# A change to a kernel

A Trainium2 kernel in raw Bass for eight cores. Each change is traced through the code before it is run; then its result is given, and at the end why.

## The reference

~~~python
import math
import jax, jax.numpy as jnp
from jax import lax
import numpy as np
D_MODEL = 1024
BATCH = 8
SEQ = 4096
DEPTH = 1
DA_HEADS = 4
DA_V_DIM = D_MODEL // (2 * DA_HEADS)
DA_HEAD_DIM = DA_V_DIM // 2
A_QK = DA_HEADS * 2 * DA_HEAD_DIM
A_V = DA_HEADS * DA_V_DIM
Q_BLOCK = 128
GLA_HEADS = 4
GLA_DV = D_MODEL // (2 * GLA_HEADS)
GLA_DK = GLA_DV // 2
B_QK = GLA_HEADS * GLA_DK
B_V = GLA_HEADS * GLA_DV
GLA_GATE_RANK = 16
GLA_TAU = 16.0
GLA_CHUNK = 64
RMS_EPS = 1e-6
SPLITS = (A_QK, A_QK, A_V, A_V,
          B_QK, B_QK, B_V, B_V, GLA_GATE_RANK,
          D_MODEL, D_MODEL)
D_IN = sum(SPLITS)
kernel_name = 'hybrid_diffattn_gla_gated_merge'
def rms_norm(x, g):
    xf = x.astype(jnp.float32)
    y = xf * lax.rsqrt(jnp.mean(xf * xf, axis=-1, keepdims=True) + RMS_EPS)
    return (y * g.astype(jnp.float32)).astype(x.dtype)
def diff_attention(q, k, v, lam, slopes):
    B, H, _, S, DH = q.shape
    nb = S // Q_BLOCK
    scale = DH ** -0.5
    qb = q.reshape(B, H, 2, nb, Q_BLOCK, DH).transpose(3, 0, 1, 2, 4, 5)
    kpos = jnp.arange(S)
    def block(args):
        qi, i = args
        s = jnp.einsum('bhmqd,bhmkd->bhmqk', qi, k).astype(jnp.float32) * scale
        qpos = i * Q_BLOCK + jnp.arange(Q_BLOCK)
        dist = (qpos[:, None] - kpos[None, :]).astype(jnp.float32)
        bias = -slopes[:, None, None, None] * dist
        s = jnp.where(dist >= 0, s + bias, -jnp.inf)
        p = jax.nn.softmax(s, axis=-1)
        pd = p[:, :, 0] - lam * p[:, :, 1]
        return jnp.einsum('bhqk,bhkd->bhqd', pd.astype(v.dtype), v)
    o = lax.map(block, (qb, jnp.arange(nb)))
    return o.transpose(1, 0, 3, 2, 4).reshape(B, S, H, v.shape[-1])
def gla_chunked(q, k, v, glog):
    B, H, S, DK = q.shape
    DV = v.shape[-1]
    n = S // GLA_CHUNK
    def to_chunks(t):
        return t.reshape(B, H, n, GLA_CHUNK, t.shape[-1]).transpose(2, 0, 1, 3, 4)
    tri = jnp.tril(jnp.ones((GLA_CHUNK, GLA_CHUNK), dtype=bool))
    def step(state, inp):
        qc, kc, vc, gc = inp
        b = jnp.cumsum(gc, axis=-2)
        o_inter = jnp.einsum('bhtk,bhkv->bhtv', qc * jnp.exp(b), state)
        rel = jnp.where(tri[:, :, None], b[:, :, :, None, :] - b[:, :, None, :, :], -jnp.inf)
        a = jnp.einsum('bhtk,bhsk,bhtsk->bhts', qc, kc, jnp.exp(rel))
        o_intra = jnp.einsum('bhts,bhsv->bhtv', a, vc)
        b_last = b[:, :, -1:, :]
        state = (jnp.exp(b_last[:, :, 0, :, None]) * state
                 + jnp.einsum('bhsk,bhsv->bhkv', kc * jnp.exp(b_last - b), vc))
        return state, o_inter + o_intra
    s0 = jnp.zeros((B, H, DK, DV), jnp.float32)
    _, o = lax.scan(step, s0, (to_chunks(q), to_chunks(k), to_chunks(v), to_chunks(glog)))
    return o.transpose(1, 0, 3, 2, 4).reshape(B, S, H, DV)
def hybrid_layer(x, g_pre, w_in, lam_q1, lam_k1, lam_q2, lam_k2, g_sub_a,
                 w_alpha, b_alpha, g_sub_b, w_up_a, w_up_b, w_out, g_post, layer_idx):
    B, S, _ = x.shape
    f32 = jnp.float32
    h = rms_norm(x, g_pre)
    proj = h @ w_in
    idx = np.cumsum(np.array(SPLITS))[:-1].tolist()
    qa, ka, va, za, qb, kb, vb, zb, lr, gate_a, gate_b = jnp.split(proj, idx, axis=-1)
    lam_init = 0.8 - 0.6 * math.exp(-0.3 * layer_idx)
    lam = (jnp.exp(jnp.sum(lam_q1.astype(f32) * lam_k1.astype(f32)))
           - jnp.exp(jnp.sum(lam_q2.astype(f32) * lam_k2.astype(f32))) + lam_init)
    slopes = jnp.exp2(-8.0 * jnp.arange(1, DA_HEADS + 1, dtype=f32) / DA_HEADS)
    qa = qa.reshape(B, S, DA_HEADS, 2, DA_HEAD_DIM).transpose(0, 2, 3, 1, 4)
    ka = ka.reshape(B, S, DA_HEADS, 2, DA_HEAD_DIM).transpose(0, 2, 3, 1, 4)
    va = va.reshape(B, S, DA_HEADS, DA_V_DIM).transpose(0, 2, 1, 3)
    oa = diff_attention(qa, ka, va, lam, slopes)
    oa = rms_norm(oa, g_sub_a) * (1.0 - lam_init)
    ya = (oa.reshape(B, S, A_V) * jax.nn.silu(za)) @ w_up_a
    glog = jax.nn.log_sigmoid((lr @ w_alpha + b_alpha).astype(f32)) / GLA_TAU
    qb = qb.reshape(B, S, GLA_HEADS, GLA_DK).transpose(0, 2, 1, 3).astype(f32) * (GLA_DK ** -0.5)
    kb = kb.reshape(B, S, GLA_HEADS, GLA_DK).transpose(0, 2, 1, 3).astype(f32)
    vb = vb.reshape(B, S, GLA_HEADS, GLA_DV).transpose(0, 2, 1, 3).astype(f32)
    glog = glog.reshape(B, S, GLA_HEADS, GLA_DK).transpose(0, 2, 1, 3)
    ob = gla_chunked(qb, kb, vb, glog).astype(x.dtype)
    ob = rms_norm(ob, g_sub_b)
    yb = (ob.reshape(B, S, B_V) * jax.nn.silu(zb)) @ w_up_b
    y = jax.nn.sigmoid(gate_a) * ya + jax.nn.sigmoid(gate_b) * yb
    return x + rms_norm(y @ w_out, g_post)
def setup_inputs(seed: int = 0) -> dict:
    key = jax.random.key(seed)
    ks = jax.random.split(key, 16)
    L = DEPTH
    nrm = jax.random.normal
    f32 = jnp.float32
    return {
        'x': nrm(ks[0], (BATCH, SEQ, D_MODEL), f32),
        'g_pre': 1.0 + 0.05 * nrm(ks[1], (L, D_MODEL), f32),
        'w_in': nrm(ks[2], (L, D_MODEL, D_IN), f32) * D_MODEL ** -0.5,
        'lam_q1': 0.1 * nrm(ks[3], (L, DA_HEAD_DIM), f32),
        'lam_k1': 0.1 * nrm(ks[4], (L, DA_HEAD_DIM), f32),
        'lam_q2': 0.1 * nrm(ks[5], (L, DA_HEAD_DIM), f32),
        'lam_k2': 0.1 * nrm(ks[6], (L, DA_HEAD_DIM), f32),
        'g_sub_a': 1.0 + 0.05 * nrm(ks[7], (L, DA_V_DIM), f32),
        'w_alpha': nrm(ks[8], (L, GLA_GATE_RANK, B_QK), f32) * GLA_GATE_RANK ** -0.5,
        'b_alpha': 0.1 * nrm(ks[9], (L, B_QK), f32),
        'g_sub_b': 1.0 + 0.05 * nrm(ks[10], (L, GLA_DV), f32),
        'w_up_a': nrm(ks[11], (L, A_V, D_MODEL), f32) * A_V ** -0.5,
        'w_up_b': nrm(ks[12], (L, B_V, D_MODEL), f32) * B_V ** -0.5,
        'w_out': nrm(ks[13], (L, D_MODEL, D_MODEL), f32) * D_MODEL ** -0.5,
        'g_post': 1.0 + 0.05 * nrm(ks[14], (L, D_MODEL), f32),
    }
def reference(x, g_pre, w_in, lam_q1, lam_k1, lam_q2, lam_k2, g_sub_a, w_alpha, b_alpha,
              g_sub_b, w_up_a, w_up_b, w_out, g_post):
    for i in range(DEPTH):
        x = hybrid_layer(x, g_pre[i], w_in[i], lam_q1[i], lam_k1[i], lam_q2[i], lam_k2[i],
                         g_sub_a[i], w_alpha[i], b_alpha[i], g_sub_b[i], w_up_a[i], w_up_b[i],
                         w_out[i], g_post[i], i)
    return x
~~~

## The kernel

This version passes the check below. Parts that the changes do not touch are left out, as marked.

~~~python
import math
from contextlib import ExitStack
import numpy as np
import ml_dtypes
import concourse.bass as bass
import concourse.mybir as mybir
from concourse.bass_utils import run_bass_kernel_spmd
F32 = mybir.dt.float32
BF16 = mybir.dt.bfloat16
AF = mybir.ActivationFunctionType
ALU = mybir.AluOpType
AX = mybir.AxisListType
S = 4096
D = 1024
T = 512
NT = S // T
DIN = 5648
EPS = 1e-6
LAM_INIT = 0.8 - 0.6 * math.exp(-0.3 * 0)
SLOPES = [2.0 ** (-8.0 * (h + 1) / 4) for h in range(4)]
C_QA, C_KA, C_VA, C_ZA, C_QB, C_KB, C_VB, C_ZB, C_LR, C_GA, C_GB = 0, 512, 1024, 1536, 2048, 2304, 2560, 3072, 3584, 3600, 4624
NEG = -30000.0
NPIECE = 7
PCOL = 2048
ENGS = ("pe", "act", "dve", "pool", "sp")
class _Op:
    __slots__ = ("eng", "fn", "deps", "is_dma", "sem", "val", "needs_inc", "seq", "know")
    def __init__(self, eng, fn, is_dma):
        self.eng = eng
        self.fn = fn
        self.deps = []
        self.is_dma = is_dma
        self.sem = None
        self.val = 0
        self.needs_inc = is_dma
        self.seq = 0
        self.know = None
class _Prog:
    def __init__(self, same_eng_sync=("act", "dve", "pool")):
        self.ops = []
        self.last_writer = {}
        self.readers = {}
        self.same_eng_sync = set(same_eng_sync)
        self.dma_slots = []
    def op(self, eng, fn, reads=(), writes=(), dma=None):
        o = _Op(eng, fn, dma is not None)
        deps = {}
        for k in reads:
            w = self.last_writer.get(k)
            if w is not None:
                deps[id(w)] = w
        for k in writes:
            w = self.last_writer.get(k)
            if w is not None:
                deps[id(w)] = w
            for r in self.readers.get(k, ()):
                deps[id(r)] = r
        o.deps = list(deps.values())
        for k in reads:
            self.readers.setdefault(k, []).append(o)
        for k in writes:
            self.last_writer[k] = o
            self.readers[k] = []
        if dma is not None:
            o.sem = dma
            if dma not in self.dma_slots:
                self.dma_slots.append(dma)
        o.seq = len(self.ops)
        self.ops.append(o)
        return o
    def emit(self, block_engines, sems):
        ops = self.ops
        for o in ops:
            for d in o.deps:
                if d.is_dma:
                    continue
                if d.eng != o.eng or (d.eng in self.same_eng_sync):
                    d.needs_inc = True
        cnt = {e: 0 for e in ENGS}
        dcnt = {}
# ... lines 81 to 91 left out
        held = {e: {} for e in ENGS}
        todo = {}
        for o in ops:
            mine = held[o.eng]
            need = {}
            for d in o.deps:
                if (not d.is_dma) and d.eng == o.eng and o.eng not in same:
                    continue
                if d.val > need.get(d.sem, (0, None))[0]:
                    need[d.sem] = (d.val, d)
            waits = []
            for s, (v, d) in sorted(need.items(), key=lambda kv: -kv[1][1].seq):
# ... lines 104 to 107 left out
                for s2, v2 in d.know.items():
                    if mine.get(s2, 0) < v2:
                        mine[s2] = v2
            todo[id(o)] = waits[::-1]
            o.know = dict(mine)
        def make(eng_name):
            my_ops = [o for o in ops if o.eng == eng_name]
            def body(e):
                for o in my_ops:
                    waits = todo[id(o)]
                    on_ins = waits[-1:] if eng_name != "pe" else []
                    for s, v in waits[:len(waits) - len(on_ins)]:
                        e.wait_ge(sems[s], v)
                    ins = o.fn(e)
                    for s, v in on_ins:
                        if ins is None:
                            e.wait_ge(sems[s], v)
                        else:
                            ins.wait_op(sems[s], v, "sem-ge")
                    if o.needs_inc and ins is not None:
                        ins.then_inc(sems[o.sem], 16 if o.is_dma else 1)
            return body
        for eng_name, deco in block_engines.items():
            deco(make(eng_name))
def _build(ntiles=NT):
    nc = bass.Bass("TRN2", target_bir_lowering=False)
    def din(name, shape, dt=F32):
        return nc.dram_tensor(name, shape, dt, kind="ExternalInput").ap()
# ... lines 136 to 143 left out
    gpost_d = din("gpost", [128, D])
    ident_d = din("ident", [128, 128], BF16)
    tri_d = din("tri", [128, 128], BF16)
    negm_d = din("negmask", [128, 128], BF16)
    ef_d = din("eftab", [128, 4])
    rmask_d = din("resetmask", [128, 512], BF16)
    out = nc.dram_tensor("out", [S, D], F32, kind="ExternalOutput").ap()
    wsc = nc.dram_tensor("wsc", [30, 128, PCOL], BF16).ap()
    P = _Prog()
    with ExitStack() as es:
        def SB(name, shape, dt):
            return es.enter_context(nc.sbuf_tensor("sb_" + name, shape, dt))
        def PSM(name, shape, dt):
            return es.enter_context(nc.psum_tensor("ps_" + name, shape, dt))
        KT = SB("KT", [128, 4, S], BF16)
        V = SB("V", [128, 4 * ntiles, 4, 130], BF16)
# ... lines 160 to 165 left out
        QT = [SB(f"QT{i}", [128, 4, T], BF16) for i in range(2)]
# ... lines 167 to 179 left out
        PT = [SB(f"PT{i}", [128, 2, 512], BF16) for i in range(2)]
# ... lines 181 to 188 left out
        ATs = SB("ATs", [128, 4, 128], BF16)
        ident = SB("ident", [128, 128], BF16)
        tri = SB("tri", [128, 128], BF16)
        negm = SB("negm", [128, 128], BF16)
        eft = SB("eft", [128, 4], F32)
        rmask = SB("rmask", [128, 512], BF16)
# ... lines 195 to 225 left out
        for nm in list(ENGS) + dma_names:
            sems[nm] = es.enter_context(nc.semaphore("s_" + nm))
        _build.sbuf_left = nc.sbuf_bytes_remaining
        block = es.enter_context(nc.Block())
        BANK = {"q0": psQ[0], "q1": psQ[1], "q2": psQ[2], "f0": psF[0], "f1": psF[1], "a0": poa[0], "a1": poa[1], "a2": poa[2]}
        idle_banks = ["f0", "f1", "q0", "q1", "q2"]
        def bank_take():
            return idle_banks.pop(0)
        def bank_give(b):
            idle_banks.append(b)
        def falloc():
            b = bank_take()
            bank_give(b)
            return b
        def bview(b):
            return BANK[b][:, :].bitcast(BF16).rearrange("p (k c) -> p k c", c=128)
        def mm(out_, lhsT, rhs, start, stop, reads, writes, **kw):
            P.op("pe", lambda e: e.matmul(out=out_, lhsT=lhsT, rhs=rhs, start=start, stop=stop, **kw), reads=reads, writes=writes)
        def dve(fn, reads, writes):
            P.op("dve", fn, reads=reads, writes=writes)
        def act(fn, reads, writes):
            P.op("act", fn, reads=reads, writes=writes)
        def pool(fn, reads, writes):
            P.op("pool", fn, reads=reads, writes=writes)
        def consts(eng, sem, items):
            for dst, src, key in items:
                P.op(eng, lambda e, dst=dst, src=src: e.dma_start(out=dst, in_=src), writes=[key], dma=sem)
            last = P.ops[-1]
            for _, _, key in items:
                P.last_writer[key] = last
# ... lines 256 to 265 left out
        XBUF = [(xb[i][:], [f"xb{i}", f"xc{i}"], f"x{i}") for i in range(3)]
        XPRO = XBUF + [(scr[:, 2 * i:2 * i + 2, :].rearrange("p a b -> p (a b)"), [f"s{2 * i}", f"s{2 * i + 1}"], f"x{3 + i}")
                       for i in range(3)] + [(tmpo[:].rearrange("p a b -> p (a b)"), ["tmpo0", "tmpo1", "tmpo2"], "x6")]
        def xbuf(i):
            return XPRO[i] if i < 7 else XBUF[(i - 7) % 3]
        x_owner = {}
        def x_load(done=None):
            if done is not None:
                del x_owner[done]
            while xst["loaded"] < len(xseq):
                i = xst["loaded"]
                ap, keys, sem = xbuf(i)
                if sem in x_owner or i >= xst["limit"]:
                    return
                x_owner[sem] = i
                xst["loaded"] += 1
                g = xseq[i]
                P.op("sp", lambda e, ap=ap, g=g: e.dma_start(out=ap, in_=x[g * 128:(g + 1) * 128, :]), writes=keys, dma=sem)
        def x_take(g):
            i = xst["used"]
            assert xseq[i] == g and i < xst["loaded"]
            xst["used"] += 1
            return xbuf(i)
# ... lines 289 to 317 left out
        def stage_load(src_ap, split):
            i = sctr[0] % 8
            sctr[0] += 1
            dst = stgK[i]
            if split > 1:
                dst = dst.rearrange("p (k c) -> p k c", k=split)
            P.op("sp", lambda e: e.dma_start(out=dst, in_=src_ap), writes=[f"stg{i}"], dma=f"stg{i}")
            return i
        def conv(dst_ap, src_ap, stg, key, scale_ap, scale_c):
            rd = [f"stg{stg}"] + (["smalls"] if scale_ap is not None else [])
            cctr[0] += 1
            on_act = cctr[0] % 2 == 0 and (scale_ap is None or scale_c == 1.0)
            if on_act:
                sc = scale_c if scale_ap is None else scale_ap
                act(lambda e: e.activation(out=dst_ap, in_=src_ap, func=AF.Copy, scale=sc), rd, [key])
            elif scale_ap is None:
                dve(lambda e: e.tensor_scalar(out=dst_ap, in0=src_ap, scalar1=scale_c, scalar2=None, op0=ALU.mult), rd, [key])
            else:
                dve(lambda e: e.tensor_scalar(out=dst_ap, in0=src_ap, scalar1=scale_ap, scalar2=scale_c, op0=ALU.mult, op1=ALU.mult),
                    rd, [key])
        PIECES = []
        PINDEX = {}
        def piece(name, kind, *args):
            PINDEX[name] = len(PIECES)
            PIECES.append((kind, args))
# ... lines 343 to 354 left out
        for i_ in range(4):
# ... lines 356 to 361 left out
            def wk(n):
                return f"w{slot}_{n}"
# ... lines 364 to 389 left out
            def finish():
                for c in convs:
                    conv(*c)
                owed[slot] = lambda: P.op("sp", lambda e: e.dma_start(out=wsc[pid], in_=base), reads=[wk(n) for n in range(4)],
                                          writes=[f"wsc{pid}"], dma=f"wst{slot}")
            return finish
        QKV = ["QA0", "QA1", "KA0", "KA1", "VA0", "VA1"]
        SEQ_Z = ["ZA0", "ZA1"]
        SEQ_E0 = ["GA0", "GB0"]
        SEQ_E = ["U0"] + [f"{n}{p_}" for p_ in range(1, 4) for n in ("GA", "GB", "U")] + [f"WO{i}" for i in range(4)]
        SEQ_G = ["VB0", "VB1", "ZB0", "ZB1", "QB0", "QB1"]
# ... lines 401 to 406 left out
        def flush(keep):
            while len(pend) > keep:
                pend.pop(0)[1]()
# ... lines 410 to 427 left out
        def acquire(name):
            i = wst["acq"]
            assert wseq[i] == name, (wseq[i], name)
            assert i < wst["loaded"], name
            while pend and pend[0][0] <= i:
                flush(len(pend) - 1)
            wst["acq"] += 1
            return i % NPIECE
        def release(n=1):
            for _ in range(n):
                emit_load()
        def chain(n, one, evict, cost=0.26):
            st = {}
            def part(lo, hi, last):
                def f():
                    if lo == 0:
                        st["b"] = bank_take()
                    for k in range(lo, hi):
                        one(st["b"], k, k == 0, k == n - 1)
                    if last:
                        evict(st["b"])
                        bank_give(st["b"])
                return f
# ... lines 451 to 453 left out
        def then(units, fn):
            c, f0, mid = units[-1]
            def f():
                f0()
                fn()
            return units[:-1] + [(c, f, mid)]
        def before(units, fn):
            c, f0, mid = units[0]
            def f():
                fn()
                f0()
            return [(c, f, mid)] + units[1:]
        def hkeys(t):
            return [f"hT{t % 2}_{s}" for s in range(4)]
        def fm_chain(t, slot_of, jj, evict):
            h = hT[t % 2]
            def one(b, k, st_, sp_):
                sl = slot_of()
                mm(BANK[b][:, :], wring[:, sl, k * 256 + jj * 128:k * 256 + (jj + 1) * 128], h[:, k, :], st_, sp_,
                   [f"w{sl}_{k // 2}"] + hkeys(t), [b])
            return chain(8, one, evict)
        def fm_piece(ts, name, evict):
            st = {}
            units = []
            for t in ts:
                for jj in range(2):
                    units += fm_chain(t, lambda: st["sl"], jj, lambda b, t=t, jj=jj: evict(t, jj, b))
            return then(before(units, lambda: st.update(sl=acquire(name))), release)
        def fm_chunk(t, names, evict):
            return (fm_piece([t], names[0], lambda t_, jj, b: evict(jj, b))
                    + fm_piece([t], names[1], lambda t_, jj, b: evict(2 + jj, b)))
        def tm_chunk(ts, names, evict):
            units = []
            st = {}
            for t in ts:
                for s in range(4):
                    def one(b, k, st_, sp_, s=s, t=t):
                        sl = st["sl"][k // 4]
                        kk = k % 4
                        mm(BANK[b][:, :], hT[t % 2][:, k, s * 128:(s + 1) * 128], wring[:, sl, kk * 512:(kk + 1) * 512], st_, sp_,
                           [f"w{sl}_{kk}", f"hT{t % 2}_{s}"], [b])
                    units += chain(8, one, lambda b, s=s, t=t: evict(t, s, b))
            return then(before(units, lambda: st.update(sl=[acquire(n) for n in names])), lambda: release(2))
        def a_stat(t, s):
            g = 4 * t + s
            ap, keys, _ = a_buf[g] = x_take(g)
            act(lambda e: e.activation(out=hb[g % 2][:], in_=ap, func=AF.Square, accum_out=ss[:, g:g + 1]),
                keys, [f"hb{g % 2}", f"ss{g}"])
            dve(lambda e: e.tensor_scalar(out=rs[:, g:g + 1], in0=ss[:, g:g + 1], scalar1=1.0 / D, scalar2=EPS,
                                          op0=ALU.mult, op1=ALU.add), [f"ss{g}"], [f"rs{g}"])
            pool(lambda e: e.tensor_tensor(out=rstd[:, g:g + 1], in0=rs[:, g:g + 1], in1=lams[:, 5:6], op=ALU.pow),
                 [f"rs{g}", "nhalf"], [f"rstd{g}"])
        a_buf = {}
        def a_norm(t, s):
            g = 4 * t + s
            ap, keys, sem = a_buf[g]
            dve(lambda e: e.tensor_scalar(out=hb[g % 2][:], in0=ap, scalar1=rstd[:, g:g + 1], scalar2=None, op0=ALU.mult),
                keys + [f"rstd{g}"], [f"hb{g % 2}"])
            x_load(sem)
        def a_tr(t, s):
            g = 4 * t + s
            b = falloc()
            v = bview(b)
            for kc in range(8):
                P.op("pe", lambda e, kc=kc: e.transpose(out=v[:, kc, :], in_=hb[g % 2][:, kc * 128:(kc + 1) * 128], identity=ident[:]),
                     reads=[f"hb{g % 2}", "ident"], writes=[b])
            h = hT[t % 2]
            if s % 2 == 0:
                dve(lambda e: e.tensor_copy(out=h[:, :, s * 128:(s + 1) * 128], in_=v), [b], [f"hT{t % 2}_{s}"])
            else:
                act(lambda e: e.activation(out=h[:, :, s * 128:(s + 1) * 128], in_=v, func=AF.Copy), [b], [f"hT{t % 2}_{s}"])
        def ev_q(t, j, b):
            dve(lambda e: e.tensor_scalar(out=QT[t % 2][:, j, :], in0=BANK[b][:, :], scalar1=0.125, scalar2=None, op0=ALU.mult),
                [b], [f"QT{t % 2}_{j}"])
        def ev_k(t, j, b):
            dve(lambda e: e.tensor_copy(out=KT[:, j, t * T:(t + 1) * T], in_=BANK[b][:, :]),
                [b], [f"KT{j}_{t}"] + ([f"stg{i}" for i in range(8)] if t == 4 else []))
        def ev_v(t, s, b):
            g = 4 * t + s
            dve(lambda e: e.tensor_tensor(out=V[:, g, :, 0:128], in0=BANK[b][:, :].rearrange("p (h c) -> p h c", c=128),
                                          in1=eft[:, :].unsqueeze(2).to_broadcast([128, 4, 128]), op=ALU.mult),
                [b, "eft"], [f"V{g}"])
        def u_qkv(t):
            return (fm_chunk(t, QKV[0:2], lambda j, b: ev_q(t, j, b)) + fm_chunk(t, QKV[2:4], lambda j, b: ev_k(t, j, b))
                    + tm_chunk([t], QKV[4:6], ev_v))
        def u_silu(t, names, dst, dkey):
            def ev(t_, s, b):
                act(lambda e: e.activation(out=ztmp[:], in_=BANK[b][:, :], func=AF.Tanh, scale=0.5), [b], ["ztmp"])
                dve(lambda e: e.scalar_tensor_tensor(out=dst[:, s, :], in0=ztmp[:], scalar=1.0, in1=BANK[b][:, :],
                                                     op0=ALU.add, op1=ALU.mult), [b, "ztmp"], dkey(s))
            return tm_chunk([t], names, ev)
        def u_za(t):
            return u_silu(t, SEQ_Z, szA, lambda s: [f"szA{s}"])
        def u_glaproj(t):
            def lr_one(b, k, st_, sp_):
                g, half = k % 4, k // 4
                mm(BANK[b][32 * g:32 * g + 32, :], wlr[:, 2 * g + half, :], hT[t % 2][:, 2 * g + half, :], half == 0, half == 1,
                   ["wlr"] + hkeys(t), [b])
            def lr_ev(b):
                dve(lambda e: e.tensor_copy(out=lrT, in_=BANK[b][:, :]), [b], ["gtB"])
            u_lr = chain(8, lr_one, lr_ev, 0.08)
            def alpha(c):
                def f():
                    b = falloc()
                    mm(BANK[b][:, :], walpha[:, c * 128:(c + 1) * 128], lrT, True, True, ["walpha", "gtB"], [b])
                    act(lambda e: e.activation(out=gl[c], in_=BANK[b][:, :], func=AF.Exp, scale=-1.0, bias=nbal[:, c:c + 1]),
                        [b, "nbal"], [f"s{c}"])
                return f
            def soft():
                for c in range(2):
                    act(lambda e, c=c: e.activation(out=gl[c], in_=gl[c], func=AF.Ln, bias=1.0, scale=1.0), [f"s{c}"], [f"s{c}"])
                for c in range(2):
                    dve(lambda e, c=c: e.tensor_tensor_scan(out=cum[c], data0=rmask[:, :], data1=gl[c], initial=0.0,
                                                            op0=ALU.mult, op1=ALU.add), [f"s{c}", "rmask"], [f"s{2 + c}"])
            def decay():
                for c in range(2):
                    act(lambda e, c=c: e.activation(out=eb[c], in_=cum[c], func=AF.Exp, scale=-1.0 / 16.0), [f"s{2 + c}"], [f"s{4 + c}"])
                    act(lambda e, c=c: e.activation(out=cum[c], in_=cum[c], func=AF.Exp, scale=1.0 / 16.0), [f"s{2 + c}"], [f"s{2 + c}"])
                for c in range(2):
                    dve(lambda e, c=c: e.tensor_copy(out=eblast[:, c, :], in_=eb[c].rearrange("p (s j) -> p s j", j=128)[:, :, 127]),
                        [f"s{4 + c}"], ["eblast"])
                for c in range(2):
                    pool(lambda e, c=c: e.tensor_tensor(out=gl[c].rearrange("p (s j) -> p s j", j=128),
                                                        in0=cum[c].rearrange("p (s j) -> p s j", j=128),
                                                        in1=eblast[:, c, :].unsqueeze(2).to_broadcast([128, 4, 128]), op=ALU.mult),
                         [f"s{2 + c}", "eblast"], [f"s{c}"])
            def ev_vb(t_, s, b):
                dve(lambda e: e.tensor_copy(out=vb[:, s, :], in_=BANK[b][:, :]), [b], [f"vb{s}"])
# ... lines 582 to 598 left out
        def g_khat():
            b = falloc()
            v = bview(b)
            for s in range(4):
                for c in range(2):
                    P.op("pe", lambda e, s=s, c=c: e.transpose(out=v[:, c * 4 + s, :], in_=khT[:, c, s * 128:(s + 1) * 128],
                                                               identity=ident[:]), reads=[f"yT{4 + c}", "ident"], writes=[b])
            dve(lambda e: e.tensor_copy(out=khat[:].rearrange("p s c j -> p c s j"), in_=v.rearrange("p (c s) j -> p c s j", c=2)),
                [b], ["khat"])
        def g_at(s):
            b = falloc()
            for c in range(2):
                mm(BANK[b][:, c * 256:(c + 1) * 256], ktT[:, c, s * 128:(s + 1) * 128], qtT[:, c, :, s * 128:(s + 1) * 128], True, True,
                   [f"ktT{c}", f"qtT{c}"], [b])
            dve(lambda e: e.tensor_tensor(out=ATs[:], in0=BANK[b][:, :].rearrange("p (h q) -> p h q", h=4),
                                          in1=tri[:].unsqueeze(1).to_broadcast([128, 4, 128]), op=ALU.mult), [b, "tri"], ["ATs"])
        def g_o(s):
            b = falloc()
            for hd in range(4):
                c, hh = hd // 2, hd % 2
                sl = slice(hd * 128, (hd + 1) * 128)
                mm(BANK[b][:, sl], qtT[:, c, hh, s * 128:(s + 1) * 128], stbf[:, c, :], True, False, [f"qtT{c}", "stbf"], [b])
                mm(BANK[b][:, sl], ATs[:, hd, :], vb[:, s, sl], False, True, ["ATs", f"vb{s}"], [b])
            dve(lambda e: e.tensor_copy(out=eb[s % 2], in_=BANK[b][:, :]), [b], [f"s{4 + s % 2}"])
        def g_decay(s):
            pool(lambda e: e.tensor_tensor(out=state[:], in0=state[:], in1=eblast[:, :, s:s + 1].to_broadcast([128, 2, 128]), op=ALU.mult),
                 ["state", "eblast"], ["state"])
        def g_s(s):
            b = falloc()
            for c in range(2):
                for hh in range(2):
                    hd = 2 * c + hh
                    mm(BANK[b][64 * hh:64 * hh + 64, c * 128:(c + 1) * 128], khat[:, s, c, 64 * hh:64 * hh + 64],
                       vb[:, s, hd * 128:(hd + 1) * 128], True, True, ["khat", f"vb{s}"], [b])
            dve(lambda e: e.tensor_tensor(out=state[:], in0=state[:], in1=BANK[b][:, 0:256].rearrange("p (c v) -> p c v", c=2), op=ALU.add),
                [b, "state"], ["state"])
            dve(lambda e: e.tensor_copy(out=stbf[:], in_=state[:]), ["state"], ["stbf"])
        def g_ew(s, scrap):
            o = eb[s % 2]
            sl = slice(s * 4, (s + 1) * 4)
            if scrap:
                q2 = scr[:, 2 + s % 2, :]
                pool(lambda e: e.tensor_tensor(out=q2, in0=o, in1=o, op=ALU.mult), [f"s{4 + s % 2}"], [f"s{2 + s % 2}"])
            else:
                for hd in range(4):
                    i = s * 4 + hd
                    dve(lambda e, hd=hd, i=i: e.scalar_tensor_tensor(out=ATs[:, hd, :], in0=o[:, hd * 128:(hd + 1) * 128], scalar=1.0,
                                                                     in1=o[:, hd * 128:(hd + 1) * 128], op0=ALU.mult, op1=ALU.mult,
                                                                     accum_out=ssb[:, i:i + 1]), [f"s{4 + s % 2}"], ["ATs", f"ssb{s}"])
        def g_ew1(s, scrap):
            sl = slice(s * 4, (s + 1) * 4)
            if scrap:
                dve(lambda e: e.reduce_sum(out=ssb[:, sl], in_=scr[:, 2 + s % 2, :].rearrange("p (h c) -> p h c", h=4), axis=AX.X),
                    [f"s{2 + s % 2}"], [f"ssb{s}"])
            dve(lambda e: e.tensor_scalar(out=rsb[:, sl], in0=ssb[:, sl], scalar1=1.0 / 128, scalar2=EPS, op0=ALU.mult, op1=ALU.add),
                [f"ssb{s}"], [f"rsb{s}"])
            pool(lambda e: e.tensor_tensor(out=rstdb[:, sl], in0=rsb[:, sl], in1=lams[:, 5:6].to_broadcast([128, 4]), op=ALU.pow),
                 [f"rsb{s}", "nhalf"], [f"rstdb{s}"])
        def g_ew2(s):
            o = eb[s % 2].rearrange("p (h c) -> p h c", h=4)
            sl = slice(s * 4, (s + 1) * 4)
            pool(lambda e: e.tensor_tensor(out=o, in0=o, in1=rstdb[:, sl].unsqueeze(2).to_broadcast([128, 4, 128]), op=ALU.mult),
                 [f"s{4 + s % 2}", f"rstdb{s}"], [f"s{4 + s % 2}"])
            pool(lambda e: e.tensor_tensor(out=gtB[:], in0=o, in1=szB[:, s, :].rearrange("p (h c) -> p h c", h=4), op=ALU.mult),
                 [f"s{4 + s % 2}", f"yT{s}"], ["gtB"])
        def g_tr(s):
            b = falloc()
            v = bview(b)
            for hd in range(4):
                P.op("pe", lambda e, hd=hd: e.transpose(out=v[:, hd, :], in_=gtB[:, hd, :], identity=ident[:]),
                     reads=["gtB", "ident"], writes=[b])
            dve(lambda e: e.tensor_copy(out=gbT[:, :, s * 128:(s + 1) * 128], in_=v[:, 0:4, :]), [b], [f"gbT{s}"])
        GB_KEYS = [f"gbT{s}" for s in range(4)]
        def u_e(t):
# ... lines 673 to 678 left out
            for p_ in range(4):
                st = {}
                gates = []
                for j in range(2):
                    for nm, dst, key in (("a", ta[j], f"s{j}"), ("b", tb[j], f"s{2 + j}")):
                        def ev(b, dst=dst, key=key):
                            act(lambda e: e.activation(out=dst, in_=BANK[b][:, :], func=AF.Tanh, scale=0.5), [b], [key])
                        u = fm_chain(t, lambda st=st, nm=nm: st[nm], j, ev)
                        if j == 0:
                            u = before(u, lambda st=st, nm=nm, p_=p_: st.update({nm: acquire(("GA" if nm == "a" else "GB") + str(p_))}))
                        gates += u
                gates = then(gates, lambda: release(2))
                if p_ == 0:
                    head = gates
                else:
                    units += gates
                for j in range(2):
                    jj = 2 * p_ + j
                    def one_a(b, k, st_, sp_, j=j, st=st):
                        sl = st["u"]
                        mm(BANK[b][:, :], wring[:, sl, k * 256 + j * 128:k * 256 + (j + 1) * 128], ga[:, k, :], st_, sp_,
                           [f"w{sl}_{k // 2}", ga_keys[k]], [b])
                    def one_b(b, k, st_, sp_, j=j, st=st):
                        sl = st["u"]
                        mm(BANK[b][:, :], wring[:, sl, 1024 + k * 256 + j * 128:1024 + k * 256 + (j + 1) * 128], gbT[:, k, :], st_, sp_,
                           [f"w{sl}_{2 + k // 2}"] + GB_KEYS, [b])
                    def ev_a(b, j=j):
                        dve(lambda e: e.scalar_tensor_tensor(out=ta[j], in0=ta[j], scalar=1.0, in1=BANK[b][:, :],
                                                             op0=ALU.add, op1=ALU.mult), [b, f"s{j}"], [f"s{j}"])
                    def ev_b(b, j=j, jj=jj):
                        dve(lambda e: e.scalar_tensor_tensor(out=tb[j], in0=tb[j], scalar=1.0, in1=BANK[b][:, :],
                                                             op0=ALU.add, op1=ALU.mult), [b, f"s{2 + j}"], [f"s{2 + j}"])
                        pool(lambda e: e.tensor_tensor(out=yT[:, jj, :], in0=ta[j], in1=tb[j], op=ALU.add),
                            [f"s{j}", f"s{2 + j}"], [f"yT{jj}"])
                    ua = chain(4, one_a, ev_a)
# ... lines 714 to 721 left out
        def run_post():
            if posts:
                posts.pop(0)[0]()
        def drain_posts():
            while posts:
                run_post()
        def u_f(t):
# ... lines 729 to 731 left out
            def fin(s):
# ... lines 733 to 736 left out
                for hh in range(2):
                    dve(lambda e, hh=hh: e.scalar_tensor_tensor(out=zg[hh], in0=zg[hh], scalar=rstdz[:, g:g + 1],
                                                                in1=ap[:, hh * 512:(hh + 1) * 512], op0=ALU.mult, op1=ALU.add),
                        [f"s{zp + hh}", f"rstdz{g}", keys[hh]], [f"s{zp + hh}"])
                P.op("sp", lambda e: e.dma_start(out=out[g * 128:(g + 1) * 128, :],
# ... lines 742 to 744 left out
            for s in range(4):
                g = 4 * t + s
                for hh in range(2):
                    def one(b, k, st_, sp_, s=s, hh=hh):
                        sl = st["sl"][k // 2]
                        mm(BANK[b][:, :], yT[:, k, s * 128:(s + 1) * 128],
                           wring[:, sl, (k % 2) * 1024 + hh * 512:(k % 2) * 1024 + (hh + 1) * 512], st_, sp_,
                           [f"yT{k}", f"w{sl}_{(k % 2) * 2 + hh}"], [b])
                    def ev(b, s=s, hh=hh, g=g):
                        act(lambda e: e.activation(out=junk[:, :], in_=BANK[b][:, :], func=AF.Square,
                                                   accum_out=ssz[:, 2 * g + hh:2 * g + hh + 1]), [b], ["junk", f"ssz{g}_{hh}"])
                        zi = 2 * ((s + 2) % 3) + hh
                        dve(lambda e: e.tensor_tensor(out=scr[:, zi, :], in0=BANK[b][:, :],
                                                      in1=gpost[:, hh * 512:(hh + 1) * 512], op=ALU.mult),
                            [b, "gpost", f"ssz{g}_{hh}"], [f"s{zi}"])
                    u = chain(8, one, ev)
                    if s == 0 and hh == 0:
                        u = before(u, lambda: st.update(sl=[acquire(f"WO{i}") for i in range(4)]))
                    if hh == 0:
                        u = before(u, lambda s=s, g=g: xr.update({s: x_take(g)}))
                    else:
                        def stat(g=g):
                            dve(lambda e: e.tensor_tensor(out=rsz[:, g:g + 1], in0=ssz[:, 2 * g:2 * g + 1], in1=ssz[:, 2 * g + 1:2 * g + 2],
                                                          op=ALU.add), [f"ssz{g}_0", f"ssz{g}_1"], [f"rsz{g}"])
                            dve(lambda e: e.tensor_scalar(out=rsz[:, g:g + 1], in0=rsz[:, g:g + 1], scalar1=1.0 / D, scalar2=EPS,
                                                          op0=ALU.mult, op1=ALU.add), [f"rsz{g}"], [f"rsz{g}"])
                            pool(lambda e: e.tensor_tensor(out=rstdz[:, g:g + 1], in0=rsz[:, g:g + 1], in1=lams[:, 5:6], op=ALU.pow),
                                 [f"rsz{g}", "nhalf"], [f"rstdz{g}"])
                        u = then(u, stat)
                    if hh == 0 and s > 0:
                        u = then(u, lambda s=s: fin(s - 1))
                    units += u
            units.append((0.0, lambda: (fin(3), release(4)), False))
            return units
        def merge(main, side):
            res = []
            n, m = len(main), len(side)
            j = 0
            for i, u in enumerate(main):
                res.append(u)
                while j < m and (j + 1) * n <= (i + 1) * m:
                    res.append(side[j])
                    j += 1
            return res + side[j:]
        def z(fn, *args):
            return (0.0, lambda: fn(*args), False)
        def w(c, fn, *args):
            return (c, lambda: fn(*args), False)
        def a_units(t):
            st = [z(a_stat, t, s) for s in range(4)]
            nm = [z(a_norm, t, s) for s in range(4)]
            tr = [w(0.6, a_tr, t, s) for s in range(4)]
            none = (0.0, lambda: None, False)
            return [st[0], st[1], nm[0], nm[1], none, tr[0], st[2], tr[1], st[3], nm[2], nm[3], none, tr[2], tr[3]]
        def core_units(k, gap, scrap):
            none = (gap, lambda: None, False)
            core = [z(g_decay, 0), w(0.6 * k, g_khat), none]
            for s in range(4):
                core += [w(0.3 * k, g_at, s)]
                core += [z(g_ew1, s - 1, scrap)] if s >= 1 else [none]
                core += [w(0.6 * k, g_o, s)]
                core += [z(g_ew2, s - 1)] if s >= 1 else []
                core += [w(0.3 * k, g_s, s), z(g_ew, s, scrap)]
                core += [z(g_decay, s + 1)] if s < 3 else []
                if s >= 1:
                    core += [none, w(0.4 * k, g_tr, s - 1)]
            return core + [none, z(g_ew1, 3, scrap), none, z(g_ew2, 3)]
        def stage_units(t):
            units = u_za(t)
            if t >= 1:
                head, body = u_e(t - 1)
                first = head + before(units, drain_posts)
                if t == 1:
                    first = merge(first, core_units(2.0, 0.5, False) + [z(lambda: None), z(lambda: None), w(0.4, g_tr, 3)])
                else:
                    first = first[0:8] + [w(0.4, g_tr, 3)] + first[8:]
                units = first + body + u_f(t - 1)
            u_lr, alpha, soft, decay, vbu, zbu, qku = u_glaproj(t)
            mid = [w(0.26, alpha(0)), w(0.26, alpha(1)), z(soft), z(decay)]
            gproj = u_lr + vbu[0:2] + mid[0:1] + vbu[2:4] + mid[1:3] + vbu[4:6] + mid[3:4] + vbu[6:] + zbu + qku
            if t >= 1 and t + 1 < ntiles:
                gproj = merge(gproj, a_units(t + 1))
            units = units + gproj
            if t + 1 == ntiles:
                units = units + core_units(3.0, 1.0, True)
            elif t >= 1:
                units = units + merge(u_qkv(t + 1), core_units(1.0, 0.0, True))
            return units
        def emit_qk(t, h, kbs):
            todo = []
            for kb in kbs:
                r = kb - 4 * t
                c0 = 0 if r < 0 else 128 * r
                rd = [f"KT{h}_{kb // 4}", f"QT{t % 2}_{h}"]
                for m in range(2):
                    b = bank_take()
                    todo.append((kb, r, c0, m, b))
                    mm(BANK[b][:, c0:512], KT[64 * m:64 * m + 64, h, kb * 128:(kb + 1) * 128],
                       QT[t % 2][64 * m:64 * m + 64, h, c0:512], True, True, rd, [b])
            for kb, r, c0, m, b in todo:
                if r >= 0:
                    mm(BANK[b][:, c0:c0 + 128], ident[:, :], negm[:, :], False, True, ["ident", "negm"], [b], skip_group_check=True)
            for kb, r, c0, m, b in todo:
                pp = kb % 2
                cbias = SLOPES[h] * (128.0 * r - 129.0)
                act(lambda e, pp=pp, m=m, c0=c0, b=b, cbias=cbias: e.activation(
                    out=PT[pp][:, m, c0:512], in_=BANK[b][:, c0:512], func=AF.Exp, bias=cbias, scale=1.0), [b], [f"PT{pp}_{m}"])
                bank_give(b)
        def emit_pv(t, h, kb):
            r = kb - 4 * t
            pp = kb % 2
            for m in range(2):
                for a in range(max(r, 0), 4):
                    i_ = 2 * a + m
                    lo = (i_ % 3) * 130
                    mm(poa[i_ // 3][:, lo:lo + 129], PT[pp][:, m, a * 128:(a + 1) * 128], V[:, kb, h, 0:129],
                       kb == 0 and i_ in (0, 4, 6), False, [f"PT{pp}_{m}", f"V{kb}", "Vz"], [f"a{i_ // 3}"], skip_group_check=True)
            if r >= 1:
                evac(r)
            if r == 3:
                post_head(t, h)
        def evac(stage):
            bank = stage - 1
            while any(held for _, held in posts):
                run_post()
            n = 3 if bank < 2 else 2
            i0 = 3 * bank
            src = poa[bank][:, 0:n * 130].rearrange("p (i c) -> p i c", c=130)
            dve(lambda e: e.reciprocal(out=rz[:, i0:i0 + n], in_=src[:, :, 128]), [f"a{bank}"], [f"rz{bank}"])
            dve(lambda e: e.tensor_tensor(out=rz[:, i0:i0 + n], in0=rz[:, i0:i0 + n], in1=lamrow[:, i0:i0 + n], op=ALU.mult),
                [f"rz{bank}", "lamrow"], [f"rz{bank}"])
            dve(lambda e: e.tensor_tensor(out=tmpo[:, i0:i0 + n, :], in0=src[:, :, 0:128],
                                          in1=rz[:, i0:i0 + n].unsqueeze(2).to_broadcast([128, n, 128]), op=ALU.mult),
                [f"a{bank}", f"rz{bank}"], [f"tmpo{bank}"])
        def post_head(t, h):
            gi = h % 2
            v4 = tmpo[:].rearrange("p (a m) c -> p a m c", m=2)
            c4 = slice(h * 4, h * 4 + 4)
            def p1():
                pool(lambda e: e.tensor_tensor(out=oaf[:], in0=v4[:, :, 0, :], in1=v4[:, :, 1, :], op=ALU.add),
                     ["tmpo0", "tmpo1", "tmpo2"], ["oaf"])
            def p2():
                pool(lambda e: e.tensor_tensor(out=tmpo[:, 0:4, :], in0=oaf[:], in1=oaf[:], op=ALU.mult), ["oaf"], ["tmpo0", "tmpo1"])
            def p2r():
                dve(lambda e: e.reduce_sum(out=ssa[:, c4], in_=tmpo[:, 0:4, :], axis=AX.X), ["tmpo0", "tmpo1"], [f"ssa{h}"])
                dve(lambda e: e.tensor_scalar(out=rsa[:, c4], in0=ssa[:, c4], scalar1=1.0 / 128, scalar2=EPS, op0=ALU.mult, op1=ALU.add),
                    [f"ssa{h}"], [f"rsa{h}"])
                pool(lambda e: e.tensor_tensor(out=rstda[:, c4], in0=rsa[:, c4], in1=lams[:, 5:6].to_broadcast([128, 4]), op=ALU.pow),
                     [f"rsa{h}", "nhalf"], [f"rstda{h}"])
            def p3():
                pool(lambda e: e.tensor_tensor(out=oaf[:], in0=oaf[:], in1=rstda[:, c4].unsqueeze(2).to_broadcast([128, 4, 128]),
                                               op=ALU.mult), ["oaf", f"rstda{h}"], ["oaf"])
                pool(lambda e: e.tensor_tensor(out=gtA[gi][:], in0=oaf[:], in1=szA[:, :, h * 128:(h + 1) * 128], op=ALU.mult),
                     ["oaf"] + [f"szA{a}" for a in range(4)], [f"gtA{gi}"])
            def p4():
                b = falloc()
                v = bview(b)
                for a in range(4):
                    P.op("pe", lambda e, a=a: e.transpose(out=v[:, a, :], in_=gtA[gi][:, a, :], identity=ident[:]),
                         reads=[f"gtA{gi}", "ident"], writes=[b])
                dve(lambda e: e.tensor_copy(out=gaT[t % 2][:, h, :].rearrange("p (a q) -> p a q", a=4), in_=v[:, 0:4, :]),
                    [b], [f"gaT{t % 2}_{h}"])
            def none():
                pass
            posts.extend([(p1, 1), (none, 1), (p2, 1), (none, 1), (none, 1), (p2r, 1), (none, 0), (p3, 0), (none, 0), (none, 0), (none, 0),
                          (none, 0), (p4, 0)])
        def run_units(units):
            for _, f, _ in units:
                f()
# ... lines 914 to 919 left out
        def pro_fm(t, nm, ev):
            res = []
            for i in range(2):
                for jj in range(2):
                    res += fm_chain(t, lambda i=i: pst[f"{nm}{i}"], jj, lambda b, i=i, jj=jj: ev(t, 2 * i + jj, b))
            return res
# ... lines 926 to 929 left out
        two = ntiles > 1
        a1 = a_units(1) if two else []
        run_units(merge(pro_fm(0, "QA", ev_q), a1[0:5]))
        emit_load()
        pst["KA0"] = acquire("KA0")
        emit_load()
        pst["KA1"] = acquire("KA1")
        consts("sp", "cstB", [(ztmp[:], w_alr, "ztmp"), (lamv_st, lamv_d, "oaf"), (tri[:], tri_d, "tri"), (negm[:], negm_d, "negm"),
                              (eft[:], ef_d, "eft"), (rmask[:], rmask_d, "rmask")])
        run_units(merge(pro_fm(0, "KA", ev_k), a1[5:]))
# ... lines 940 to 946 left out
        setup_small()
        run_units(tm_chunk([0, 1] if two else [0], QKV[4:6], ev_v))
        prev = []
        for t in range(ntiles):
# ... lines 951 to 953 left out
            done = [0.0]
            def pump(target):
                while units and done[0] + 0.5 * units[0][0] <= target:
                    c, f, _ = units.pop(0)
                    f()
                    done[0] += c
                    if c > 0:
                        run_post()
            i = 0
            for h in range(4):
                for kb in range(0, 4 * t + 4, 2):
                    if prev:
                        emit_pv(*prev[0])
                        run_post()
                    pump(total * (i + 0.8) / nsteps)
                    if prev:
                        emit_pv(*prev[1])
                    emit_qk(t, h, (kb, kb + 1))
                    run_post()
                    i += 2
                    pump(total * i / nsteps)
                    prev = [(t, h, kb), (t, h, kb + 1)]
            run_units(units)
            if t == 0:
                consts("sp", "cstC", [(gpost[:], gpost_d, "gpost")])
                xst["limit"] = len(xseq)
                x_load()
        emit_pv(*prev[0])
        emit_pv(*prev[1])
        head, body = u_e(ntiles - 1)
        tail = head[0:4] + [w(0.4, g_tr, 3)] + head[4:] + body + u_f(ntiles - 1)
        for _, f, _ in tail:
            f()
            run_post()
        P.op("sp", lambda e: None, reads=[], writes=["s0", "s1", "s2", "s3", "s4", "s5"])
        P.emit({"pe": block.tensor, "act": block.scalar, "dve": block.vector, "pool": block.gpsimd, "sp": block.sync}, sems)
    return nc
def _host_consts():
    bf = ml_dtypes.bfloat16
    k = np.arange(128)[:, None]
    q = np.arange(128)[None, :]
    tri = (q >= k).astype(np.float32)
    negm = np.where(k > q, NEG, 0.0).astype(np.float32)
    rmask = np.ones((128, 512), np.float32)
    rmask[:, ::128] = 0.0
    return {
        "ident": np.eye(128, dtype=np.float32).astype(bf),
        "tri": tri.astype(bf),
        "negmask": negm.astype(bf),
        "eftab": np.stack([np.exp(SLOPES[h] * (np.arange(128) - 127.0)) for h in range(4)], axis=1).astype(np.float32),
        "resetmask": rmask.astype(bf),
    }
_CACHE = {}
def kernel(x, g_pre, w_in, lam_q1, lam_k1, lam_q2, lam_k2, g_sub_a, w_alpha, b_alpha, g_sub_b, w_up_a, w_up_b, w_out, g_post):
    f = np.float32
    x = np.asarray(x, f)
    if "nc" not in _CACHE:
        _CACHE["nc"] = _build(NT)
    nc = _CACHE["nc"]
    smalls = np.zeros((128, 12), f)
    smalls[:, 0:8] = np.asarray(g_pre, f)[0].reshape(8, 128).T
    smalls[:, 8] = np.asarray(g_sub_a, f)[0]
    smalls[:, 9] = np.asarray(g_sub_b, f)[0]
    smalls[:, 10:12] = np.asarray(b_alpha, f)[0].reshape(2, 128).T
    lamv = np.concatenate([np.asarray(v, f)[0] for v in (lam_q1, lam_k1, lam_q2, lam_k2)])[None, :].repeat(128, 0)
    w_alr = np.zeros((128, 512), f)
    for g in range(4):
        w_alr[32 * g:32 * g + 16, 0:256] = np.asarray(w_alpha, f)[0]
    w_alr[:, 256:512].reshape(128, 8, 32)[:, :, 0:16] = np.asarray(w_in, f)[0][:, C_LR:C_LR + 16].reshape(8, 128, 16).transpose(1, 0, 2)
    shared = {
        "w_in": np.ascontiguousarray(np.asarray(w_in, f)[0]),
        "w_up_a": np.ascontiguousarray(np.asarray(w_up_a, f)[0]),
        "w_up_b": np.ascontiguousarray(np.asarray(w_up_b, f)[0]),
        "w_out": np.ascontiguousarray(np.asarray(w_out, f)[0]),
        "w_alr": w_alr,
        "smalls": smalls,
        "lamv": np.ascontiguousarray(lamv),
        "gpost": np.ascontiguousarray(np.asarray(g_post, f)[0][None, :].repeat(128, 0)),
    }
    shared.update(_host_consts())
    cores = x.shape[0]
    in_maps = [dict(shared, x=np.ascontiguousarray(x[b])) for b in range(cores)]
    res = run_bass_kernel_spmd(nc, in_maps, core_ids=list(range(cores)))
    return np.stack([res.results[b]["out"] for b in range(cores)], axis=0).astype(np.float32)
~~~

## The check

Each version is built for the chip and then run in the instruction-level simulator with its race detector on. The run must end, and the outputs must be finite and agree with the reference within bounds. A version can fail by a data race, a semaphore race, a deadlock, NaN or inf, wrong values, a read of memory that it has not written, or a refusal by the build. The simulator fills memory that was never written with NaN and refuses most reads of bytes that still belong to an earlier tile.

## Change 1, to the kernel above

~~~diff
--- before.py
+++ after.py
@@ -19,7 +19,6 @@
 LAM_INIT = 0.8 - 0.6 * math.exp(-0.3 * 0)
 SLOPES = [2.0 ** (-8.0 * (h + 1) / 4) for h in range(4)]
 C_QA, C_KA, C_VA, C_ZA, C_QB, C_KB, C_VB, C_ZB, C_LR, C_GA, C_GB = 0, 512, 1024, 1536, 2048, 2304, 2560, 3072, 3584, 3600, 4624
-NEG = -30000.0
 NPIECE = 7
 PCOL = 2048
 ENGS = ("pe", "act", "dve", "pool", "sp")
@@ -842,23 +841,28 @@
                     mm(BANK[b][:, c0:512], KT[64 * m:64 * m + 64, h, kb * 128:(kb + 1) * 128],
                        QT[t % 2][64 * m:64 * m + 64, h, c0:512], True, True, rd, [b])
             for kb, r, c0, m, b in todo:
-                if r >= 0:
-                    mm(BANK[b][:, c0:c0 + 128], ident[:, :], negm[:, :], False, True, ["ident", "negm"], [b], skip_group_check=True)
-            for kb, r, c0, m, b in todo:
                 pp = kb % 2
                 cbias = SLOPES[h] * (128.0 * r - 129.0)
                 act(lambda e, pp=pp, m=m, c0=c0, b=b, cbias=cbias: e.activation(
-                    out=PT[pp][:, m, c0:512], in_=BANK[b][:, c0:512], func=AF.Exp, bias=cbias, scale=1.0), [b], [f"PT{pp}_{m}"])
+                    out=PT[pp][:, m, c0:512], in_=BANK[b][:, c0:512], func=AF.Exp, bias=cbias, scale=1.0), [b],
+                    [f"PT{pp}_{m}"] + ([f"PD{pp}"] if r >= 0 else []))
                 bank_give(b)
+                if r >= 0 and m == 1:
+                    dg = PT[pp][:, :, c0:c0 + 128]
+                    dve(lambda e, dg=dg: e.tensor_tensor(out=dg, in0=dg, in1=negm[:, :].unsqueeze(1).to_broadcast([128, 2, 128]), op=ALU.min),
+                        ["negm"], [f"PD{pp}"])
         def emit_pv(t, h, kb):
             r = kb - 4 * t
             pp = kb % 2
-            for m in range(2):
-                for a in range(max(r, 0), 4):
+            blocks = [(m, a) for m in range(2) for a in range(max(r + 1, 0), 4)] + ([(m, r) for m in range(2)] if r >= 0 else [])
+            opened = set()
+            for m, a in blocks:
                     i_ = 2 * a + m
                     lo = (i_ % 3) * 130
+                    first = kb == 0 and i_ // 3 not in opened
+                    opened.add(i_ // 3)
                     mm(poa[i_ // 3][:, lo:lo + 129], PT[pp][:, m, a * 128:(a + 1) * 128], V[:, kb, h, 0:129],
-                       kb == 0 and i_ in (0, 4, 6), False, [f"PT{pp}_{m}", f"V{kb}", "Vz"], [f"a{i_ // 3}"], skip_group_check=True)
+                       first, False, [f"PD{pp}" if a == r else f"PT{pp}_{m}", f"V{kb}", "Vz"], [f"a{i_ // 3}"], skip_group_check=True)
             if r >= 1:
                 evac(r)
             if r == 3:
@@ -993,7 +997,7 @@
     k = np.arange(128)[:, None]
     q = np.arange(128)[None, :]
     tri = (q >= k).astype(np.float32)
-    negm = np.where(k > q, NEG, 0.0).astype(np.float32)
+    negm = np.where(k > q, 0.0, np.inf).astype(np.float32)
     rmask = np.ones((128, 512), np.float32)
     rmask[:, ::128] = 0.0
     return {
~~~

### Trace

1. The hunks, in order.
- Hunk 1 removes the constant `NEG`.
- Hunk 2, `emit_qk`: removes the mask matmul `ident.T @ negm` into the score bank. The exp now also writes key `PD{pp}` when `r >= 0`. A new VectorE `min` on `dg = PT[pp][:, :, c0:c0 + 128]`, shape [128, 2, 128], reads `negm` and writes only `PD{pp}`.
- Hunk 2, `emit_pv`: reorders the blocks so that the diagonal comes last, computes the start flag from `opened`, and lets diagonal matmuls read `PD{pp}` instead of `PT{pp}_{m}`. Banks a0, a1, a2.
- Hunk 3: `negm` holds 0 where `k > q` and +inf elsewhere, in bf16.

2. Leftover name and removed waits. In the printed lines `NEG` was used only in `_host_consts`, which hunk 3 rewrites. The removed matmul read `ident` and `negm` and wrote `b`. The exp still reads `[b]`, whose last writer is now the score matmul with `True, True`. The `min` reads `negm`, whose last writer is the final `cstB` DMA set by `consts`.

3. Is the `min` ordered after both exps? With t=0, h=0, kbs=(0,1), `todo` is (0,m0), (0,m1), (1,m0), (1,m1). Exp (0,m0) writes `PT0_0` and `PD0`. Exp (0,m1) writes `PT0_1` and `PD0`, so it depends on the first, and "act" is in `same_eng_sync`. The `min` writes `PD0` and takes `last_writer` exp (0,m1) as a dependency. Both halves of `dg` are therefore complete when it starts.

4. Do diagonal matmuls wait for the mask? For `a == r` they read `PD{pp}`, last written by the `min`. For `a > r` they read columns `a*128` and up, outside `c0:c0 + 128`, under `PT{pp}_{m}`. At t=0, kb=1: c0=128, the `min` covers 128:256, and the other blocks a=2,3 read 256:512. These ranges are disjoint.

5. Can the next exp overwrite `PT[pp]` under a diagonal read? Case `r >= 0` next: t=0, kb=0 then kb=2. The exp for kb=2 writes `PD0`, whose readers are the two diagonal matmuls of kb=0. `emit_pv(*prev[0])` and `emit_pv(*prev[1])` are traced before `emit_qk`, so those readers are recorded. The same holds from (0,h,kb=2) to (0,h+1,kb=0), where r=0.

6. Case `r < 0` next, the suspicion. At t=1, h=0, kb=6 (r=2, pp=0) and kb=7 (r=3, pp=1) are followed by h=1, kb=0 and kb=1 with r=-4, -3. These exps write `PT[pp][:, m, 0:512]` under `PT{pp}_{m}` only, without `PD`. For kb=7, `range(4, 4)` is empty, so the blocks are (0,3), (1,3), both reading `PD1`. `PT1_0` has no reader since the kb=7 exp wrote it. No key on `PT` links the new exp to those matmuls or to the `min`. The same occurs at the turn from (t=0,h=3,kb=3) to (t=1,h=0,kb=1).

7. Does another edge close it? The new exp reads `[b]`, written by the score matmul of the new pair. In the loop, `emit_pv(*prev[1])` precedes `emit_qk(t, h, (kb, kb + 1))`, so on the TensorE queue the diagonal matmuls of kb=6 and kb=7 stand before every new score matmul. The exp waits on the semaphore increment attached to that score matmul (`ins.then_inc`). The Trainium skill, "TensorE: Matmul & The Clock Gate", states that matmuls start and end in program order, which makes one increment on the last matmul sound. The diagonal matmuls use `PT` as the stationary operand, and their weight loads precede their own matmuls, which end before the score matmul ends. The read of `PT` is thus finished before the exp starts. The `min` is covered through a chain: the diagonal matmul waits on it by `e.wait_ge` on the PE queue, the score matmul follows, and the exp waits on that. The counter assignment in `emit` is left out (lines 81 to 91, 104 to 107).

8. The other direction: an `r < 0` use followed by an `r >= 0` use. At t=1, kb=2 (r=-2) reads `PT0_0`, `PT0_1` in all eight blocks. The kb=4 exps write those keys and wait for the readers, and the `min` follows the exps.

9. Start flags. The Trainium skill, "PSUM — Partial Sum Buffer", states that a first matmul clears the written-bits of the whole bank, and that later groups on disjoint columns then overwrite. Here the groups of a bank are open together and no memset zeroes it first, so one start per bank for each head, on the first matmul issued there, is required.
- t=0, kb=0, r=0: order (0,1),(0,2),(0,3),(1,1),(1,2),(1,3),(0,0),(1,0) gives i_ = 2,4,6,3,5,7,0,1 and banks 0,1,2,1,1,2,0,0. Starts fall on 2, 4, 6. Slots 3,5,7,0,1 at their own `lo` find clear bits and overwrite.
- t≥1, kb=0, r<0: `max(r + 1, 0)` is 0, so i_ = 0,2,4,6,1,3,5,7 and starts fall on 0, 4, 6, as before.
- kb>0: `first` is false. At r=-1 `max(0, 0)` gives all four blocks with no diagonal. At r=2 the set is a=3 plus a=2, the old `range(2, 4)`.

The calls to `evac(r)` stay after all matmuls of the step, with the same bank keys.

10. Values before the mask. The exp now sees unmasked scores. The bias is `SLOPES[h] * (128*r - 129)`, largest at h=0, r=3: 0.25 × 255 = 63.75. Scores are dot products of 64 unit-variance pairs scaled by 0.125, so about unit variance, with extremes near 6. The fp32 and bf16 range ends near exp(88.7), so exp(70) stays finite. The bias is uniform over the block, so masked entries share the distribution of the unmasked entries. After `min`, entries with `k > q` become 0 and the rest keep their value, since min(p, +inf) = p. Partitions are keys and columns are queries in both `PT` and `negm`. The old exp(-30000 + …) was also 0.

11. Infinity in `negm`. The table now holds +inf in DRAM and SBUF, moved by a plain DMA. It enters only a `min` against finite values and never a product, so no output or computed value turns infinite. Whether the simulator objects to an infinite operand, the Trainium skill does not say. This stays open as a risk.

12. Legality and neighbours of the `min`. All operands are bf16 in SBUF and start at partition 0, so the two inputs share a quadrant. The broadcast has the same form as the `tri` operand in `g_at`, a zero step on a middle dim. The operation is in place with identical output and input patterns. Its VectorE neighbours (`evac`, bank evictions) touch other buffers. It waits only on earlier-traced ops, so no cycle can form. No buffer is added.

13. Weighing. No fault is certain on the printed lines. The riskiest access is the exp of (t≥1, kb=0 or 1) over columns that the previous diagonal matmuls read under `PD{pp}`. It is closed by its read of `[b]`, with `emit_pv(*prev[1])` placed before `emit_qk` on the in-order TensorE. The next risk is the +inf constant, which would show as a non-finite report. The version is expected to pass.

Verdict before the run: it passes the check (chance of passing: 72 in 100).

### Result

The version produced NaN or inf.

~~~text
NonfiniteError: negmask has 8256 nonfinite elements, 50.390625%
~~~

## Trying a fix

Step 11 left this risk open, and step 13 named its report. `negmask` is `negm`, whose +inf fills `q >= k`: 128·129/2 = 8256 of 16384, 50.390625%. The repair needs a finite bf16 bound above every unmasked exp; other printed tables are finite.

~~~diff
--- before.py
+++ after.py
@@ -998,5 +998,5 @@
     q = np.arange(128)[None, :]
     tri = (q >= k).astype(np.float32)
-    negm = np.where(k > q, 0.0, np.inf).astype(np.float32)
+    negm = np.where(k > q, 0.0, 3.0e38).astype(np.float32)
     rmask = np.ones((128, 512), np.float32)
     rmask[:, ::128] = 0.0
~~~

3.0e38 stays finite in float32 and bf16, and lies far above exp(70), about 2.5e30, so `min` still keeps every unmasked value and zeroes the masked ones. No operation or buffer changes. The first fault may have hidden a race over `PT`, since `PD{pp}` readers are ordered before a later `r < 0` exp only through the TensorE queue; steps 6 and 7 support that order, so a pass is likely. Chance of passing: 82 in 100.

The patched version passed the check.

The run confirms that the finite bound is accepted and that the outputs agree with the reference; the patched version was not run on a chip. The patch takes the infinity out of the table. For every p below 3.0e38 the `min` returns what it returned with +inf, so on the printed lines the kernel computes the same and only the check is quieted. It adds no order and gives up no part of the change: `min` still returns 0 for masked entries and p for any p below 3.0e38. No other printed table needs mending.

## Why change 1 failed

The deciding rule comes from the message: the check refuses a non-finite element in the input `negmask` itself, although on the printed lines only a `min` consumes it. The message names no instruction, so where the refusal happens is not shown. Before the change the same table held only `NEG = -30000.0` and 0, both finite, and the masking was done by a matmul into the score bank. On the printed lines likely only the check objects to the infinity; a chip's answer is not shown.

The trace in hindsight. Step 11 reached the line and left it "open as a risk"; step 13 ranked it second, behind the ordering of the exp. The unchecked assumption was that only outputs and computed values are tested for finiteness.

The infinite table is built on every schedule, and the check lists "NaN or inf" among the failures. That belonged above the ordering suspicion, which step 7 had already closed. The result shows that step 13's "The version is expected to pass" was false, and that the fault which it did not count as certain stands in a printed line.

The bias in step 10 and the start flags in step 9 hold on recount. The exp writes without a `PD` key of steps 6 and 7 also stand in the patched version and raised no race in the simulator.

To carry over. When a change puts an infinity or a NaN into a table that the host hands to the kernel, such as a mask, count it as a non-finite failure under this check even if it only feeds a `min`. For a large finite bound, check that it survives the bf16 cast and exceeds the values it must pass through.
